# A change to a kernel

A Trainium2 kernel in raw Bass. Each change is traced through the code before it is run; then its result is given, and at the end why.

## The inputs

From the reference program:

~~~python
D_MODEL = 1024
BATCH = 1
SEQ = 256
DEPTH = 2
HEAD_DIM = 64
N_SB_HEADS = 8
N_MOBA_HEADS = 8
N_ATT_HEADS = N_SB_HEADS + N_MOBA_HEADS
ATT_W = N_ATT_HEADS * HEAD_DIM
SB_QBLOCK = 128
MOBA_BLOCK = 256
MOBA_TOPK = 3
MOBA_QBLOCK = 32
N_RET_HEADS = 4
RET_DK = D_MODEL // N_RET_HEADS
RET_DV = 2 * RET_DK
RET_QK_W = N_RET_HEADS * RET_DK
RET_V_W = N_RET_HEADS * RET_DV
RET_CHUNK = 128
D_FF = -(-8 * D_MODEL // 768) * 256
ROPE_THETA = 10000.0
NORM_EPS = 1e-6
GN_EPS = 1e-5
NEG = -1e30
N_EVEN = (DEPTH + 1) // 2
N_ODD = DEPTH // 2
CONV_WIDTH = 512
CONV_GROUPS = 8
CONV_K = 3
MLA_HEADS = 8
MLA_Q_LORA = 256
MLA_KV_LORA = 128
MLA_NOPE = 64
MLA_ROPE = 32
MLA_V = 64
MLA_QK = MLA_NOPE + MLA_ROPE
DIL_PATTERNS = ((128, 1), (512, 4), (2048, 16))
DIL_GROUPS = len(DIL_PATTERNS)
DIL_HEADS = 8
DIL_HEAD_DIM = 64
DIL_WIDTH = DIL_HEADS * DIL_HEAD_DIM
N_BRANCH = 3
Q_BLOCK = 128
EPS = 1e-6
SPLIT_POINTS = tuple(int(v) for v in np.cumsum(SPLIT_SIZES)[:-1])
def setup_inputs(seed=0):
    out = dict(first_inputs(seed))
    for name, value in second_inputs(seed + 1).items():
        if name != "x":
            out[name + "_2"] = value
    return out
def setup_inputs(seed=0):
    import zlib
    import numpy as np
    out = dict(_drawn_inputs(seed))
    spreads = {}
    factors = {'norm_g_2': 2.719,
     'b_gate_2': 2.784,
     'conv_b_2': 6.39,
     'q_a_norm_g_2': 8.0,
     'kv_a_norm_g_2': 8.0,
     'mla_q_norm_g_2': 8.0,
     'mla_k_norm_g_2': 8.0,
     'dil_q_norm_g_2': 8.0,
     'dil_k_norm_g_2': 8.0}
    for name, (base, spread) in spreads.items():
        noise = np.random.default_rng([zlib.crc32(name.encode()), seed]).standard_normal(out[name].shape)
        drawn = base * np.exp(spread * noise) if base else spread * noise
        out[name] = jnp.asarray(drawn.astype(out[name].dtype))
    for name, factor in factors.items():
        out[name] = (out[name] * factor).astype(out[name].dtype)
    return out
~~~

## The kernel

This version passes the check below. Parts that the changes do not touch are left out, as marked.

~~~python
from contextlib import ExitStack
import numpy as np
import concourse.bass as bass
from concourse import mybir
D = 1024
T = 256
P = 128
KT = D // P
HD = 64
D_FF = 2816
FT = D_FF // P
EPS = 1e-6
GN_EPS = 1e-5
MASKED = 1e30
LAYERS2 = 2
# ... lines 16 to 25 left out
N_BLOCKS = B_HYB + LAYERS2 * HYB_BLOCKS
# ... lines 27 to 36 left out
G_END = G_HYB + LAYERS2 * HYB_TILES
# ... lines 38 to 52 left out
N_COLS = C_HYB + LAYERS2 * LC
# ... lines 54 to 100 left out
        self.eng, self.sem, self.n = eng, sem, 0
# ... lines 102 to 105 left out
    def wait(self, n=None):
# ... lines 107 to 113 left out
def build(nc, a, out):
# ... lines 115 to 120 left out
    ctx = ExitStack()
    with ctx:
        def sb(name, shape, dt=fp32, stack=ctx):
            return stack.enter_context(nc.sbuf_tensor(name, shape, dt))
        def sem(name):
            return ctx.enter_context(nc.semaphore(name))
        x = sb("x", [P, KT, T])
        sq = sb("sq", [P, KT, T])
        hb = sb("hb", [P, 24])
        slopes = sb("slopes", [P, 24])
        h = sb("h", [P, KT, 2 * T], f32r)
        silc = sb("silc", [P, 2 * 8])
        raw = sb("raw", [P, 4, 1024])
        whi = sb("whi", [P, 4, 1024], f32r)
        wlo = sb("wlo", [P, 4, 1024], f32r)
        rstd = sb("rstd", [P, T])
        cols = sb("cols", [P, N_COLS])
        lcol = sb("lcol", [P, LC])
        nq = sb("nq", [P, 3])
        mod = sb("mod", [P, 96])
        modA = sb("modA", [P, 8])
        ident = sb("ident", [P, P])
        ones = sb("ones", [P, P])
        mark = sb("mark", [P, HYB_S])
        cmask = sb("cmask", [P, 384])
        G = ctx.enter_context(nc.psum_tensor("G", [P, 2, 512], fp32))
        S = ctx.enter_context(nc.psum_tensor("S", [P, 3, 512], fp32))
        Tp = ctx.enter_context(nc.psum_tensor("Tp", [P, 2, 512], fp32))
        O = ctx.enter_context(nc.psum_tensor("O", [P, 512], fp32))
        first = ExitStack()
        sb("gap_first", [P, 8], stack=first)
        aw = sb("aw", [P, ADA_SLOTS, 1024], stack=first)
        cs = sb("cs", [P, 1024], stack=first)
        silcb = sb("silcb", [P, 8, 32], stack=first)
        att = ExitStack()
        sqk = sb("sqk", [P, 8, T], stack=att)
        mqk = sb("mqk", [P, 8, T], stack=att)
        mro = sb("mro", [P, 8, T], stack=att)
        rtmp = sb("rtmp", [P, 2, T], stack=att)
        vtok = sb("vtok", [P, 2, 1024], stack=att)
        zs = sb("zs", [P, 8, 384], stack=att)
        sp = sb("sp", [P, 8, 384], stack=att)
        pr = sb("pr", [P, 2, 384], stack=att)
        pt = sb("pt", [P, 2, 384], stack=att)
        mn = sb("mn", [P, 2, 2], stack=att)
        rs = sb("rs", [P, 2, 2], stack=att)
        ri = sb("ri", [P, 2, 2], stack=att)
        sb("gap_oh", [P, 40], stack=att)
        oh = sb("oh", [P, KT, 2 * T], f32r, stack=att)
        usum = sb("usum", [P, P], stack=att)
        sbm = sb("sbm", [P, 384], stack=att)
        mcos = sb("mcos", [P, T], stack=att)
        msin = sb("msin", [P, T], stack=att)
        att.close()
        start = ExitStack()
        adaw = sb("adaw", [P, 16, 1024], stack=start)
        adrow = sb("adrow", [P, 2, 512], stack=start)
        start.close()
        ffn = ExitStack()
        ah = sb("ah", [P, FT, 2 * T], f32r, stack=ffn)
        sg = sb("sg", [P, 2, T], stack=ffn)
        af = sb("af", [P, 2, T], stack=ffn)
        ffn.close()
        ret = ExitStack()
        rqk = sb("rqk", [P, 16, T], stack=ret)
        rv = sb("rv", [P, 2, 2048], stack=ret)
        rg = sb("rg", [P, 16, T], stack=ret)
        rp = sb("rp", [P, 2, 384], stack=ret)
        rcos = sb("rcos", [P, T], stack=ret)
        rsin = sb("rsin", [P, T], stack=ret)
        dec = sb("dec", [P, 4, T], stack=ret)
        sb("gap_yr", [P, T], stack=ret)
        yr = sb("yr", [P, 16, 2 * T], f32r, stack=ret)
        vsum = sb("vsum", [P, 4, 2, 2], stack=ret)
        vm4 = sb("vm4", [P, 4, 2], stack=ret)
        ret.close()
        first.close()
# ... lines 198 to 204 stand in the diff
        dv = sb("dv", [P, 2, 1536], stack=second)
        qkT = sb("qkT", [96, 8, 2 * T], stack=second)
        vm = sb("vm", [P, 2, 512], stack=second)
        bz = sb("bz", [P, 4, T], stack=second)
        cz = sb("cz", [P, 4, T], stack=second)
        sn = sb("sn", [P, 2, 1024], stack=second)
        bias = sb("bias", [P, 1024], stack=second)
        pt2 = sb("pt2", [P, 2, 1024], stack=second)
        mn2 = sb("mn2", [P, 2, 2, 3], stack=second)
        mj = sb("mj", [P, 2, 2], stack=second)
        rs2 = sb("rs2", [P, 2, 2], stack=second)
        rj = sb("rj", [P, 2, 2], stack=second)
        hpair = sb("hpair", [P, T], stack=second)
        ua = sb("ua", [P, 2 + T], stack=second)
        at = sb("at", [P, 4, T], stack=second)
        over = ExitStack()
        cF = sb("cF", [P, 3, T], stack=over)
        csq = sb("csq", [P, 3, T], stack=over)
        cr = sb("cr", [P, 2, T], stack=over)
        sb("gap_kpT", [32, T], stack=over)
        kpe = sb("kpe", [P, 2, 32], stack=over)
        qk = sb("qk", [P, 2, 2, 8 * 96], stack=over)
        over.close()
        sb("gap_yh", [P, 16], stack=second)
        yh = sb("yh", [P, 12, 2 * T], f32r, stack=second)
        u = yh[:, 4:12, :]
        s32 = sb("s32", [P, 32], stack=second)
        second.close()
        wuq = sn[:, :, :].rearrange("p a c -> p (a c)")[:, 0:1536].rearrange("p (k n) -> p k n", k=2)
        kpT = ua[0:32, 2:2 + T]
        ra = hpair
# ... lines 236 to 241 stand in the diff
                     ("o_rows", [P, LAYERS2, 2, 96])):
            sb(n, t, stack=mh_stack)
        mh = sb("mh", [P, KT, 2 * T], f32r, stack=mh_stack)
        th = sb("th", [P, 6, T], stack=mh_stack)
        mg = sb("mg", [P, 2, T], stack=mh_stack)
        mh_stack.close()
        sq2 = ExitStack()
        sb("o2_gap", [P, 8], stack=sq2)
        for n, t in (("o2_dist", [P, 1024]), ("o2_bones", [P, P]), ("o2_lcs", [P, 2, 2, 16]),
                     ("o2_rows", [P, LAYERS2, 2, 96]), ("o2_dqk", [P, 24, T]), ("o2_dv", [P, 2, 1536])):
            sb(n, t, stack=sq2)
        qks = sb("qks", [P, 2, 2, 8 * 96], stack=sq2)
        sq2.close()
        w_raw = [sem(f"w_raw{i}") for i in range(4)]
        w_hi, w_lo = sem("w_hi"), sem("w_lo")
        blk_done = sem("blk_done")
        tok_done = sem("tok_done")
        slot_free = [sem(f"slot_free{i}") for i in range(4)]
        sq_ready = sem("sq_ready")
        sq_summed = sem("sq_summed")
        ss_done = sem("ss_done")
        ln_done = sem("ln_done")
        rstd_ready = sem("rstd_ready")
        t_ready = sem("t_ready")
        hi_ready = sem("hi_ready")
        h_ready = sem("h_ready")
        s_done, s_free = sem("s_done"), sem("s_free")
        t_done, t_free = sem("t_done"), sem("t_free")
        o_done, o_free = sem("o_done"), sem("o_free")
        o_hi = sem("o_hi")
        in_c, in_ones = sem("in_c"), sem("in_ones")
        in_x, in_cols, in_const, in_att = sem("in_x"), sem("in_cols"), sem("in_const"), sem("in_att")
        in_ret, in_hyb, in_small = sem("in_ret"), sem("in_hyb"), sem("in_small")
        ada_first = [sem(f"ada_first{i}") for i in range(8)]
        ada_raw = [sem(f"ada_raw{i}") for i in range(ADA_SLOTS)]
        ada_done = sem("ada_done")
        rows_done, rows_copied = sem("rows_done"), sem("rows_copied")
        cols_done, vec_ready, gain_done = sem("cols_done"), sem("vec_ready"), sem("gain_done")
        silu_col = sem("silu_col")
        silu_c = sem("silu_c")
        cs_wide, cs_copied = sem("cs_wide"), sem("cs_copied")
        rope_ready = sem("rope_ready")
        sb_ln, sb_sp, sb_a = sem("sb_ln"), sem("sb_sp"), sem("sb_a")
        p_ready, pn_ready = sem("p_ready"), sem("pn_ready")
        ah_hi, ah_ready = sem("ah_hi"), sem("ah_ready")
        r_sc, r_pt, r_o, r_of = sem("r_sc"), sem("r_pt"), sem("r_o"), sem("r_of")
        r_sq, r_added, r_norm, r_y, r_hi, r_lo = (sem(n) for n in ("r_sq", "r_added", "r_norm", "r_y", "r_hi", "r_lo"))
        rv_mean, rv_ready = sem("rv_mean"), sem("rv_ready")
# ... lines 290 to 295 stand in the diff
        tanh_ready = sem("tanh_ready")
        a_ready = sem("a_ready")
        y_hi, y_lo = sem("y_hi"), sem("y_lo")
        half_done = sem("half_done")
        m_ready, m_hi, m_lo = sem("m_ready"), sem("m_hi"), sem("m_lo")
        lcol_ready = sem("lcol_ready")
        gain0_ready = sem("gain0_ready")
        u_hi, u_lo = sem("u_hi"), sem("u_lo")
        sqf_ready, sqf_summed = sem("sqf_ready"), sem("sqf_summed")
        ra_ready, mf_ready, mf_root = sem("ra_ready"), sem("mf_ready"), sem("mf_root")
        cs_scaled, csq_ready, z_ready = sem("cs_scaled"), sem("csq_ready"), sem("z_ready")
        dve_own, act_own, pool_own = sem("dve_own"), sem("act_own"), sem("pool_own")
        stored = sem("stored")
        def gslot(g):
            return G[:, g % 2, 0:T]
        def entry_gain(l, k):
            c = C_HYB + LC + L_NORM + k
            return cols[:, c:c + 1] if l else gain0[:, k:k + 1]
        def first_tile(b):
# ... lines 315 to 320 stand in the diff
        @block.sync
        def _(sp_):
            sp_.dma_start(silc[:, 0:8], a["c"]).then_inc(in_c, 16)
            sp_.dma_start(cs[0:1, :], a["crow"]).then_inc(in_c, 16)
            sp_.dma_start(ones[:, :], a["ones"]).then_inc(in_ones, 16)
            sp_.dma_start(x[:, :, :], a["x"]).then_inc(in_x, 16)
            sp_.dma_start(cols[:, :], a["cols"]).then_inc(in_cols, 16)
            for q in range(8):
                if q == 4:
                    for n in range(4):
                        sp_.dma_start(raw[:, n, :], a["w"][n]).then_inc(w_raw[n], 16)
                sp_.dma_start(adaw[:, 2 * q:2 * q + 2, :], a["ada"][2 * q:2 * q + 2].rearrange("r p c -> p r c"))\
                   .then_inc(ada_first[q], 16)
            for dst, name in ((usum, "usum"), (sbm, "sbm"), (mcos, "mcos"), (msin, "msin")):
                sp_.dma_start(dst[:, :], a[name]).then_inc(in_att, 16)
            for dst, name in ((ident, "ident"), (cmask, "cmask"), (slopes, "slopes")):
                sp_.dma_start(dst[:, :], a[name]).then_inc(in_const, 16)
            with sp_.Fori(1, N_BLOCKS // 4) as t:
                for s in range(4):
                    sp_.wait_ge(w_lo, t * 4 - 3 + s)
                    sp_.dma_start(raw[:, s, :], a["w"][t * 4 + s]).then_inc(w_raw[s], 16)
            for m in range(1, KT, 2):
                for g in (G_END - KT + m - 1, G_END - KT + m):
                    sp_.wait_ge(slot_free[g % 4], taken(g))
                sp_.dma_start(out[:, m - 1:m + 1, :], x[:, m - 1:m + 1, :]).then_inc(stored, 16)
            sp_.wait_ge(stored, 16 * KT // 2)
        @block.gpsimd
        def _(pool):
            pool.wait_ge(ada_first[7], 16)
            for r in range(ADA_LATER):
                if r >= ADA_SLOTS:
# ... lines 352 to 363 stand in the diff
                    pool.wait_ge(s_free, L1_S + l * HYB_S + (score_uses(8 + k // 3) - 2 + k % 3 if j >= 3 else 0))
                    c = 8 * grp + head
                    w = DIST[grp].stop - DIST[grp].start
                    pool.tensor_tensor(bias[:, DIST[grp]], dist[:, DIST[grp]], slopes[:, c:c + 1].broadcast_to([P, w]),
                                       ALU.mult).then_inc(bias_ready, 1)
        @block.tensor
        def _(pe):
            def run(b, g, n_out, k_of, moving, b4=0, g4=0, each_k=None, half=None):
                t = 0
                for m in range(n_out):
                    if g + m >= 2:
                        pe.wait_ge(slot_free[(g + m - 2) % 4], taken(g + m - 2) + g4)
                    o = gslot(g + m)
                    for k in range(k_of):
                        c = t % 8
                        slot = (b + t // 8) % 4
                        if c == 0:
                            pe.wait_ge(w_lo, b + t // 8 + 1 + 4 * b4)
                        if each_k is not None and m == 0:
                            each_k(k)
                        mv = moving(m, k)
                        wh, wl = whi[:, slot, c * P:(c + 1) * P], wlo[:, slot, c * P:(c + 1) * P]
                        pe.matmul(o, wh, mv[:, 0:T], start=(k == 0), stop=False)
                        pe.matmul(o, wh, mv[:, T:2 * T], start=False, stop=False)
                        ins = pe.matmul(o, wl, mv[:, 0:T], start=False, stop=(k == k_of - 1))
                        t += 1
                        if t % 8 == 0:
                            ins.then_inc(blk_done, 1)
                        elif half is not None and k == k_of - 1:
                            ins.then_inc(half, 1)
                assert t % 8 == 0
            def run_late(b, g, k_of, early, moving, each_k, b4=0, g4=0):
                ended, told = set(), 0
                for m, ks in ((0, range(early)), (1, range(early)), (0, range(early, k_of)), (1, range(early, k_of))):
                    o = gslot(g + m)
                    if ks[0] == 0:
                        pe.wait_ge(slot_free[(g + m - 2) % 4], taken(g + m - 2) + g4)
                    for k in ks:
                        n, c = (m * k_of + k) // 8, k % 8
                        slot = (b + n) % 4
                        if c == 0:
                            pe.wait_ge(w_lo, b + n + 1 + 4 * b4)
                        if m == 0:
                            each_k(k)
                        mv = moving(m, k)
                        wh, wl = whi[:, slot, c * P:(c + 1) * P], wlo[:, slot, c * P:(c + 1) * P]
                        pe.matmul(o, wh, mv[:, 0:T], start=(k == 0), stop=False)
                        pe.matmul(o, wh, mv[:, T:2 * T], start=False, stop=False)
                        ins = pe.matmul(o, wl, mv[:, 0:T], start=False, stop=(k == k_of - 1))
                        if c == 7:
                            ended.add(n)
                            new = 0
                            while told in ended:
                                told, new = told + 1, new + 1
                            if new:
                                ins.then_inc(blk_done, new)
                n = 2 * k_of // 8
                run(b + n, g + 2, 6, k_of, moving, b4=b4, g4=g4)
            def run_tokens(b, g, j, b4=0, g4=0, by_parity=False):
                for jj, tt in {0: ((0, 0), (0, 1)), 1: ((1, 0), (1, 1)), 2: ((2, 0),), 3: ((3, 0), (2, 1), (3, 1))}[j]:
                    slot = (b + jj) % 4
                    o = G[:, (g + tt) % 2, :]
                    if jj == 0:
                        pe.wait_ge(slot_free[(g + tt - 2) % 4], taken(g + tt - 2) + g4)
                        pe.wait_ge(slot_free[(g + tt) % 4], taken(g + tt - 4) + g4)
                    if tt == 0:
                        pe.wait_ge(w_lo, b + jj + 1 + 4 * b4)
                    for kk in range(2):
                        k = 2 * jj + kk
                        if by_parity:
                            hh, hl = even_odd(h[:, k, 0:T])[:, tt, :], even_odd(h[:, k, T:2 * T])[:, tt, :]
                        else:
                            hh, hl = h[:, k, tt * P:(tt + 1) * P], h[:, k, T + tt * P:T + (tt + 1) * P]
                        wh, wl = whi[:, slot, kk * 512:(kk + 1) * 512], wlo[:, slot, kk * 512:(kk + 1) * 512]
                        pe.matmul(o, hh, wh, start=(k == 0), stop=False)
                        pe.matmul(o, hl, wh, start=False, stop=False)
# ... lines 440 to 444 left out
            def run_two(b, g, base, b4=0, g4=0, src=None, ready=None):
                src = h if src is None else src
                hi_, lo_ = (hi_ready, h_ready) if ready is None else ready
# ... lines 448 to 451 left out
                for k in range(KT):
                    pe.wait_ge(hi_, base + k + 1)
# ... lines 454 to 458 left out
                for n in range(2):
                    for k in range(KT):
                        if n == 0:
                            pe.wait_ge(lo_, base + k + 1)
# ... lines 463 to 482 left out
            def sum_squares(base, k):
                pe.wait_ge(sq_ready, base + k + 1)
                ins = pe.matmul(S[:, 2, 0:T], ones[:, :], sq[:, k, :], start=(k == 0), stop=(k == KT - 1))
                if k == KT - 1:
                    ins.then_inc(ss_done, 1)
            def sum_of_squares(n):
                pe.wait_ge(sq_summed, n)
                pe.matmul(S[:, 2, 0:T], ones[:, :], sq[:, 0, :], start=True, stop=False)
                keep_busy(2, S[:, 0, :])
                pe.wait_ge(sq_ready, 8 * n + KT)
                pe.matmul(S[:, 2, 0:T], ones[:, :], sq[:, KT - 1, :], start=False, stop=True).then_inc(ss_done, 1)
                keep_busy(8, S[:, 0, :])
            def ada_rows(half, vec):
                if half:
                    pe.wait_ge(rows_copied, vec + 1)
                for kk in range(2):
                    q = 4 * half + 2 * vec + kk
                    pe.wait_ge(ada_first[q], 16)
                    for j in range(4):
                        ins = pe.matmul(Tp[32 * j:32 * j + 32, vec, :], silcb[:, 4 * kk + j, :],
# ... lines 503 to 542 left out
            def transposes_p(src):
                slot = use_t()
                for j in range(3):
                    ins = pe.transpose(Tp[:, slot, j * P:(j + 1) * P], src[:, j * P:(j + 1) * P], ident[:, :])
                ins.then_inc(t_done, 1)
# ... lines 548 to 572 left out
            keep_busy(8, Tp[:, 0, :])
# ... lines 574 to 641 left out
            def ffn(b, g, n):
                run_two(b, g, 8 * n)
                run(b + 2, g + 2, 2, 8, of_h)
                with pe.Fori(1, FT // 2) as i:
# ... lines 646 to 676 left out
            def ret_sum(hh):
                slot = use_t()
                pe.wait_ge(r_added, hh + 1)
                pe.matmul(Tp[:, slot, 0:T], ones[:, :], sq[:, 4, :], start=True, stop=True).then_inc(t_done, 1)
# ... lines 681 to 695 left out
            run_late(B_RET_O, G_RET_O, 16, 12, lambda m, k: yr[:, k, :], lambda k: pe.wait_ge(r_lo, k // 4 + 1))
            sum_of_squares(3)
            ffn(B_FFN1, G_FFN1, 3)
            down(B_DOWN1, G_DOWN1, 1)
            for l in range(LAYERS2):
                b4, g4 = l * (HYB_BLOCKS // 4), l * (HYB_TILES // 4)
                s_ring = Ring(3, L1_S + l * HYB_S)
                t_ring = Ring(2, L1_T + l * HYB_T)
                o_ring = Ring(1, L1_O + l * HYB_O)
                t_base = L1_T + l * HYB_T
                def use_s():
                    slot, freed, _ = s_ring.next()
                    pe.wait_ge(s_free, freed)
                    return slot
                def use_t():
                    slot, freed, _ = t_ring.next()
                    pe.wait_ge(t_free, freed)
                    return slot
                def to_keys(src, at_cols):
                    slot = use_t()
                    for j, c in enumerate(at_cols):
                        ins = pe.transpose(Tp[:, slot, j * P:(j + 1) * P], src[:, c:c + P], ident[:, :])
                    ins.then_inc(t_done, 1)
                def block1(j):
                    run(B_HYB + j, G_HYB + j, 1, 8, of_h, b4=b4, g4=g4)
                def block_u(j):
                    run(B_HYB + j, G_HYB + j, 1, 8, lambda m, k: u[:, k, :], b4=b4, g4=g4)
                def entry_sums():
                    pe.wait_ge(sq_summed, 4 + l)
                    pe.wait_ge(sq_ready, 8 * (5 + l))
                    pe.matmul(S[:, 2, 0:T], ones[:, :], sq[:, 0, :], start=True, stop=False)
                    ins = pe.matmul(S[:, 2, 0:T], ones[:, :], sq[:, KT - 1, :], start=False, stop=True)
                    if l == 0:
                        pe.wait_ge(sqf_summed, 1)
                        pe.wait_ge(sqf_ready, 8)
                        pe.matmul(S[:, 1, 0:T], ones[:, :], sqf[:, 0, :], start=True, stop=False)
                        ins = pe.matmul(S[:, 1, 0:T], ones[:, :], sqf[:, KT - 1, :], start=False, stop=True)
                    ins.then_inc(ss_done, 1)
                run_two(B_HYB, G_HYB, l * 8, b4, g4, u, (u_hi, u_lo))
                entry_sums()
                for j in range(2, 8):
                    block_u(j)
                def lora_sums(tiles):
                    pe.wait_ge(csq_ready, l + 1)
                    slot = use_t()
                    for k in tiles:
                        ins = pe.matmul(Tp[:, slot, 0:T], ones[:, :], csq[:, k, :], start=(k == tiles[0]),
                                        stop=(k == tiles[-1]))
                    ins.then_inc(t_done, 1)
                def rotary_key():
                    slot = use_t()
                    for j in range(2):
                        ins = pe.matmul(Tp[:, slot, 32 * j:32 * j + 32], kpT[:, j * P:(j + 1) * P], ident[0:32, 0:32],
                                        start=True, stop=True)
                    ins.then_inc(t_done, 1)
                def mla_projections():
                    pe.wait_ge(cn_ready, l + 1)
                    pe.wait_ge(in_small, l * 32 + 32)
                    for tt in range(2):
                        for half in range(2):
                            slot = use_s()
                            for k in range(2):
                                ins = pe.matmul(S[:, slot, 0:384], cF[:, k, tt * P:(tt + 1) * P],
                                                wuq[:, k, 384 * half:384 * half + 384], start=(k == 0), stop=(k == 1))
                            ins.then_inc(s_done, 1)
                    for half in range(2):
                        for tt in range(2):
                            slot = use_s()
                            pe.matmul(S[:, slot, :], cF[:, 2, tt * P:(tt + 1) * P], wkv[:, 512 * half:512 * half + 512],
                                      start=True, stop=True).then_inc(s_done, 1)
                def mla_transposes(hh):
                    slot = use_t()
                    pe.wait_ge(qk_ready, l + 1)
                    for n in range(2):
                        for tt in range(2):
                            ins = pe.transpose(Tp[0:96, slot, (2 * n + tt) * P:(2 * n + tt + 1) * P],
                                               qk[:, n, tt, 96 * hh:96 * hh + 96], ident[:, :])
# ... lines 773 to 780 stand in the diff
                        run(B_HYB + H_DQ, G_HYB + H_DQ, 1, 8, of_h, b4=b4, g4=g4,
                            each_k=lambda k: pe.wait_ge(h_ready, 32 + l * 8 + k + 1))
                    else:
                        block1(H_DQ + j)
                    if j >= 1:
                        d_sums(j - 1)
                    if j == 1:
                        lora_sums((0, 1))
                    if j == 2:
                        lora_sums((2,))
                    if j == 3:
                        rotary_key()
                    if j == 5:
                        mla_projections()
                    if j >= 19:
                        mla_transposes(j - 19)
                for j in range(12):
                    run_tokens(B_HYB + H_DV + j // 4 * 4, G_HYB + H_DV + j // 4 * 4, j % 4, b4, g4, by_parity=True)
                    if j == 0:
                        d_sums(23)
                    if j < 3:
                        mla_transposes(5 + j)
                def mla_scores(i):
                    slot = use_s()
                    q, kk = qkT[:, i, 0:T], qkT[:, i, T:2 * T]
                    pe.matmul(S[:, slot, 0:P], q[:, 0:P], kk[:, 0:P], start=True, stop=True)
                    pe.matmul(S[:, slot, P:384], q[:, P:T], kk, start=True, stop=True).then_inc(s_done, 1)
                def dil_scores(head, between):
                    p, e = head // 2, head % 2
                    for part, units in enumerate((((3 * p + 2 * e, 0, 1), (3 * p + 2 * e, 64, 2)), ((3 * p + 1, 64 * e, 0),))):
                        if part:
                            between()
                        slots = [use_s() for _ in units]
                        for qt in range(2):
                            for slot, (t, o, grp) in zip(slots, units):
                                tile = slice(qt * P, (qt + 1) * P)
                                ins = pe.matmul(S[:, slot, PLACES[grp][qt][0]], dqk[o:o + 64, t, tile],
                                                dqk[o:o + 64, 12 + t, tile if grp else slice(0, T)], start=True, stop=True)
                                if qt:
                                    ins.then_inc(s_done, 1)
                def third_group(i):
                    if i > 8:
                        to_keys(sn[:, (i - 1) % 2, :], WEIGHT_TILES[1])
                def pair_outs(p):
                    _, freed, _ = o_ring.next()
                    pe.wait_ge(o_free, freed)
                    last = 2 * p + 1
                    n = last + 1 if last < 8 else 8 + 2 * (last - 7)
                    pe.wait_ge(t_free, t_base + (HYB_T - 24 + n))
                    for grp in range(1 if last < 8 else 3):
                        for kt in range(2):
                            for e in range(2):
                                i = 2 * p + e
                                to = O[64 * e:64 * e + 64, 0:T]
                                if i < 8:
                                    to, v = to[:, P * kt:T], vm[:, kt, 64 * i:64 * i + 64]
                                    w = pt2[:, e, T * kt:T + P * kt]
                                elif grp == 0:
                                    v, w = dv[:, kt, 64 * (i - 8):64 * (i - 7)], pt2[:, e, 512 + T * kt:512 + T * (kt + 1)]
                                else:
                                    c = T * (grp - 1) + P * kt
                                    to, v = to[:, P * kt:P * kt + P], dv[:, kt, 512 * grp + 64 * (i - 8):512 * grp + 64 * (i - 7)]
                                    w = pt2[:, e, c:c + P]
                                ins = pe.matmul(to, v, w, start=(grp == 0 and kt == 0),
                                                stop=(grp == (0 if last < 8 else 2) and kt == 1))
                    ins.then_inc(o_done, 1)
                for i in range(17):
                    if i == 0:
                        block1(BESIDE[0][0])
                        for g in range(G_HYB + H_CZ - 4, G_HYB + H_CZ):
                            pe.wait_ge(slot_free[g % 4], taken(g) + g4)
                        pe.wait_ge(t_free, t_base + (HYB_T - 24))
                        pe.wait_ge(d_norm, l * 24 + 24)
                    if i < 8:
                        mla_scores(i)
                    elif i < 16:
# ... lines 857 to 881 left out
        def _(act):
# ... lines 883 to 889 left out
            def square_x(k):
                act.activation(sq[:, k, :], x[:, k, :], ACT.Square).then_inc(sq_ready, 1)
# ... lines 892 to 896 left out
            def norm_hi(base_t, base_h, shift):
                for k in range(KT):
                    act.wait_ge(t_ready, base_t + k + 1)
                    if shift is None:
                        ins = act.activation(h[:, k, 0:T], sq[:, k, :], ACT.Copy)
                    else:
                        ins = act.activation(h[:, k, 0:T], sq[:, k, :], ACT.Identity, bias=mod[:, shift + k:shift + k + 1])
                    ins.then_inc(hi_ready, 1)
            t_ring = Ring(2)
            def evac_t(dst, n=384, scale=1.0):
                slot, _, done = t_ring.next()
                act.wait_ge(t_done, done)
                act.activation(dst, Tp[:, slot, 0:n], ACT.Copy, scale=scale).then_inc(t_free, 1)
# ... lines 910 to 926 left out
            for half in range(2):
                for vec in range(2):
# ... lines 929 to 931 left out
                    act.activation(adrow[:, vec, :], Tp[:, vec, :], ACT.Copy).then_inc(rows_copied, 1)
# ... lines 933 to 937 left out
                for k in range(4 * half, 4 * half + 4):
                    act.wait_ge(t_ready, k + 1)
                    act.activation(h[:, k, 0:T], sq[:, k, :], ACT.Identity, bias=mod[:, k:k + 1]).then_inc(hi_ready, 1)
# ... lines 941 to 1016 left out
            def ffn(b, g):
                with act.Fori(0, FT // 2) as i:
# ... lines 1019 to 1037 left out
            def ret_part(hh, part):
                if part == 1:
# ... lines 1040 to 1043 left out
                    act.activation(sq[:, 4:8, :], out4, ACT.Square).then_inc(r_sq, 1)
                    if hh:
                        act.wait_ge(r_lo, hh)
                    act.activation(sq[:, 0:4, :], out4, ACT.Copy).then_inc(r_of, 1)
                elif part == 3:
                    slot, _, done = t_ring.next()
                    act.preload_act_table_set(LNEXP)
                    act.wait_ge(t_done, done)
                    act.activation(rstd[:, :], Tp[:, slot, 0:T], ACT.Ln, bias=GN_EPS, scale=1.0 / 512).then_inc(t_free, 1)
# ... lines 1053 to 1055 left out
                    act.activation(yr[:, 4 * hh:4 * hh + 4, 0:T], sq[:, 0:4, :], ACT.Copy).then_inc(r_hi, 1)
# ... lines 1057 to 1096 left out
            for l in range(LAYERS2):
# ... lines 1098 to 1100 left out
                def wait_t():
                    slot, _, done = t_ring.next()
                    act.wait_ge(t_done, done)
# ... lines 1104 to 1116 left out
                def norm_tiles(ks):
                    for k in ks:
                        act.wait_ge(t_ready, 32 + l * 8 + k + 1)
                        act.activation(h[:, k, 0:T], sq[:, k, :], ACT.Copy).then_inc(hi_ready, 1)
# ... lines 1121 to 1151 left out
                def lora_root(n, width):
                    slot = wait_t()
                    act.activation(cr[:, n, :], Tp[:, slot, 0:T], ACT.Ln, bias=EPS, scale=1.0 / width).then_inc(t_free, 1)
                    act.wait_ge(t_free, L1_T + l * HYB_T + t_ring.n)
                    act.activation(cr[:, n, :], cr[:, n, :], ACT.Exp, scale=-0.5).then_inc(c_ready, 1)
                def rotary_key():
                    slot = wait_t()
                    act.activation(kpe[:, :, :], Tp[:, slot, 0:64].rearrange("p (j c) -> p j c", j=2),
                                   ACT.Copy).then_inc(t_free, 1)
                def d_root(j):
# ... lines 1162 to 1164 left out
                    act.activation(at[:, j % 2, :], Tp[:, slot, 0:T], ACT.Ln, bias=EPS, scale=1.0 / HD).then_inc(t_free, 1)
                    act.wait_ge(t_free, L1_T + l * HYB_T + t_ring.n)
                    act.activation(at[:, j % 2, :], at[:, j % 2, :], ACT.Exp, scale=-0.5).then_inc(d_rs, 1)
                def qk_across(hh):
                    slot = wait_t()
                    act.activation(qkT[:, hh, :], Tp[0:96, slot, :], ACT.Copy).then_inc(t_free, 1)
                for j in range(24):
                    done(H_DQ + j)
                    dq = even_odd(gslot(G_HYB + H_DQ + j))
                    act.activation(sq[:, j % 8, :].rearrange("p (two i) -> p two i", two=2), dq, ACT.Square).then_inc(d_sq, 1)
# ... lines 1175 to 1193 left out
                for j in range(12):
# ... lines 1195 to 1206 left out
                    if 1 <= j <= 4:
                        act.wait_ge(z_ready, l * 4 + j)
                        act.activation(sq[:, j - 1, :], bz[:, j - 1, :], ACT.Tanh, scale=0.5).then_inc(tanh_ready, 1)
# ... lines 1210 to 1224 left out
                def head_block(j):
                    done(j)
                    t, kind = (j - H_A) // 4, (j - H_A) % 4
                    if j < H_A:
                        act.activation(cz[:, j - H_CZ, :], gslot(G_HYB + j), ACT.Tanh, scale=0.5).then_inc(tanh_ready, 1)
# ... lines 1230 to 1234 left out
                for i in range(18):
# ... lines 1236 to 1247 left out
                    if 1 <= i <= 16:
                        for c0, c1 in ((0, 384),) if i <= 8 else ((0, 512), (512, 1024)):
                            slot = wait_t()
                            act.activation(pt2[:, (i - 1) % 2, c0:c1], Tp[:, slot, 0:c1 - c0], ACT.Copy).then_inc(t_free, 1)
# ... lines 1252 to 1276 left out
        def _(dve):
            chain = Chain(dve, dve_own)
            def lo(n, r4=0):
                s = n % 4
                dve.wait_ge(w_hi, n + 1 + 4 * r4)
                dve.tensor_tensor(wlo[:, s, :], raw[:, s, :], whi[:, s, :], ALU.subtract).then_inc(w_lo, 1)
# ... lines 1283 to 1295 left out
            def norm(n_rstd, base_t, base_h, gain, shift, then_lo=()):
                dve.wait_ge(rstd_ready, n_rstd)
                for k in range(KT):
                    dve.scalar_tensor_tensor(out=sq[:, k, :], in0=x[:, k, :], scalar=gain(k), in1=rstd[:, :],
                                             op0=ALU.mult, op1=ALU.mult).then_inc(t_ready, 1)
                for k in range(KT):
                    dve.wait_ge(hi_ready, base_h + k + 1)
                    if shift is None:
                        ins = dve.tensor_tensor(h[:, k, T:2 * T], sq[:, k, :], h[:, k, 0:T], ALU.subtract)
                    else:
                        ins = dve.scalar_tensor_tensor(out=h[:, k, T:2 * T], in0=sq[:, k, :], scalar=shift(k),
                                                       in1=h[:, k, 0:T], op0=ALU.add, op1=ALU.subtract)
# ... lines 1308 to 1319 left out
            for half in range(2):
# ... lines 1321 to 1330 left out
                for k in range(k0, k0 + 4):
                    dve.scalar_tensor_tensor(out=sq[:, k, :], in0=x[:, k, :], scalar=modA[:, k:k + 1], in1=rstd[:, :],
# ... lines 1333 to 1337 left out
                for k in range(k0, k0 + 4):
                    dve.wait_ge(hi_ready, k + 1)
                    dve.scalar_tensor_tensor(out=h[:, k, T:2 * T], in0=sq[:, k, :], scalar=mod[:, k:k + 1],
                                             in1=h[:, k, 0:T], op0=ALU.add, op1=ALU.subtract).then_inc(h_ready, 1)
# ... lines 1342 to 1344 left out
            def rope_moba(n):
# ... lines 1346 to 1354 left out
                chain.link(dve.tensor_tensor(RA, RA, rtmp[:, :, :], ALU.subtract))
# ... lines 1356 to 1362 left out
            def minus_sums(hh):
                slot = wait_s()
                dve.tensor_tensor(zs[:, hh, :], zs[:, hh, :], S[:, slot, 0:384], ALU.subtract).then_inc(s_free, 1)
            def o_split(p):
                dve.wait_ge(o_hi, p + 1)
                o = (p + 4) % 8
                dve.tensor_tensor(oh[:, o, T:2 * T], att_out(p), oh[:, o, 0:T], ALU.subtract).then_inc(o_free, 1)
            def moba_minima(i):
                slot = wait_s()
                if i >= 2:
                    dve.wait_ge(t_done, 0 + i - 1)
# ... lines 1374 to 1414 left out
            def x_update(b, n_blocks, g, ends, gate, scale=None, last=False, later=()):
                norms[0] += 1
                dve.wait_ge(ada_done, 8 * gate + 8 - 16)
                def add_squares(m):
# ... lines 1419 to 1421 left out
                    ins = dve.tensor_tensor(sq[:, 0, :], sq[:, 0, :], sq[:, m, :], ALU.add)
# ... lines 1423 to 1445 left out
            def ffn(b, g, later=()):
                for i in range(FT // 2):
                    for q in range(2):
# ... lines 1449 to 1456 left out
                        dve.tensor_tensor(ah[:, i * 2 + q, T:2 * T], af[:, q, :], ah[:, i * 2 + q, 0:T],
                                          ALU.subtract).then_inc(ah_ready, 1)
# ... lines 1459 to 1465 left out
            def rope_ret(n):
# ... lines 1467 to 1470 left out
                dve.tensor_tensor(sq[:, 0:4, :], A, sin, ALU.mult)
                chain.link(dve.tensor_tensor(sq[:, 4:8, :], B, sin, ALU.mult))
                dve.tensor_tensor(A, A, cos, ALU.mult)
                chain.link(dve.tensor_tensor(B, B, cos, ALU.mult))
                dve.tensor_tensor(A, A, sq[:, 4:8, :], ALU.subtract)
                dve.tensor_tensor(B, B, sq[:, 0:4, :], ALU.add).then_inc(rope_ready, 1)
                dve.wait_ge(rope_ready, 3 + n)
            def ret_part(hh, part):
# ... lines 1479 to 1482 left out
                elif part == 2:
                    dve.wait_ge(r_sq, hh + 1)
                    chain.link(dve.tensor_tensor(sq[:, 4:6, :], sq[:, 4:6, :], sq[:, 6:8, :], ALU.add))
                    dve.tensor_tensor(sq[:, 4, :], sq[:, 4, :], sq[:, 5, :], ALU.add).then_inc(r_added, 1)
                elif part == 3:
                    dve.wait_ge(r_norm, hh + 1)
                    for m in range(4):
                        c = C_RETGN + 4 * hh + m
                        ins = dve.scalar_tensor_tensor(out=sq[:, m, :], in0=sq[:, m, :], scalar=cols[:, c:c + 1],
                                                       in1=rstd[:, :], op0=ALU.mult, op1=ALU.mult)
                    chain.link(ins)
                    dve.tensor_tensor(sq[:, 0:4, :], sq[:, 0:4, :], rg[:, 4 * hh:4 * hh + 4, :], ALU.mult).then_inc(r_y, 1)
                    dve.wait_ge(r_hi, hh + 1)
                    dve.tensor_tensor(yr[:, 4 * hh:4 * hh + 4, T:2 * T], sq[:, 0:4, :], yr[:, 4 * hh:4 * hh + 4, 0:T],
                                      ALU.subtract).then_inc(r_lo, 1)
# ... lines 1498 to 1520 left out
            def entry_low(l, m):
                dve.wait_ge(u_hi, 8 * l + m + 1)
                dve.scalar_tensor_tensor(out=u[:, m, T:2 * T], in0=x[:, m, :], scalar=entry_gain(l, m), in1=u[:, m, 0:T],
                                         op0=ALU.mult, op1=ALU.subtract).then_inc(u_lo, 1)
            def entry_add(l, m):
                sets = [(sq, sq_ready, 8 * (4 + l), sq_summed)]
# ... lines 1527 to 1562 left out
            for l in range(LAYERS2):
# ... lines 1564 to 1576 left out
                dve.tensor_copy(lcol[:, :], cols[:, C_HYB:].rearrange("p (l c) -> p l c", l=LAYERS2)[:, l, :])\
# ... lines 1578 to 1582 left out
                def norm_tiles(ks):
                    for k in ks:
                        dve.scalar_tensor_tensor(out=sq[:, k, :], in0=x[:, k, :], scalar=entry_gain(l, k), in1=rstd[:, :],
                                                 op0=ALU.mult, op1=ALU.mult).then_inc(t_ready, 1)
                def norm_low(ks):
                    for k in ks:
                        dve.wait_ge(hi_ready, 32 + l * 8 + k + 1)
                        dve.tensor_tensor(h[:, k, T:2 * T], sq[:, k, :], h[:, k, 0:T], ALU.subtract).then_inc(h_ready, 1)
# ... lines 1591 to 1628 left out
                def z_gate(n):
                    dve.wait_ge(z_ready, l * 4 + n + 1)
                    dve.wait_ge(tanh_ready, l * 12 + n + 1)
                    dve.scalar_tensor_tensor(out=bz[:, n, :], in0=sq[:, n, :], scalar=1.0, in1=bz[:, n, :],
# ... lines 1633 to 1669 left out
                def mla_rope(n):
# ... lines 1671 to 1680 left out
                    dve.tensor_tensor(x1, x1, t2, ALU.subtract)
# ... lines 1682 to 1686 left out
                def d_norm_tile(j):
                    dve.wait_ge(d_rs, l * 24 + j + 1)
# ... lines 1689 to 1692 left out
                for j in range(24):
# ... lines 1694 to 1704 left out
                    if j == 12:
                        dve.wait_ge(in_hyb, 64)
# ... lines 1707 to 1746 left out
                def y_split(idx, src):
                    y_n[0] += 1
                    dve.wait_ge(y_hi, l * 12 + y_n[0])
                    dve.tensor_tensor(yh[:, idx, T:2 * T], src, yh[:, idx, 0:T], ALU.subtract).then_inc(y_lo, 1)
                def head_block(j):
                    n = G_HYB + j
                    if j < H_A:
                        dve.wait_ge(tanh_ready, l * 12 + (4 + j - H_CZ + 1))
                        freed(dve.scalar_tensor_tensor(out=cz[:, j - H_CZ, :], in0=cz[:, j - H_CZ, :], scalar=1.0,
# ... lines 1756 to 1781 left out
                def pair_gate(p):
                    z = bz[:, p, :] if p < 4 else cz[:, p - 4, :]
# ... lines 1784 to 1806 left out
                for mm in range(4):
                    for q in range(6):
# ... lines 1809 to 1833 left out
                        if q in (3, 5):
                            m = 2 * mm + q // 4
                            dve.wait_ge(m_hi, l * 8 + m + 1)
                            dve.scalar_tensor_tensor(out=mh[:, m, T:2 * T], in0=mg[:, m % 2, :], scalar=0.5,
                                                     in1=mh[:, m, 0:T], op0=ALU.mult, op1=ALU.subtract).then_inc(m_lo, 1)
# ... lines 1839 to 1848 left out
def tables():
# ... lines 1850 to 1866 left out
    t["bones"] = np.kron(np.eye(2), np.ones((64, 64))).astype(f)
    def angles(d):
        inv = f(10000.0) ** (-np.arange(0, d, 2, dtype=f) / f(d))
        return (np.arange(T, dtype=f)[:, None] * inv[None, :]).astype(f)
# ... lines 1871 to 1894 left out
def lay_out(i):
# ... lines 1896 to 1911 left out
    for l in range(LAYERS2):
# ... lines 1913 to 1933 left out
    for l in range(LAYERS2):
# ... lines 1935 to 1938 left out
    kv = i["w_ukv_2"].reshape(LAYERS2, P, 8, 2, 64).transpose(0, 1, 3, 2, 4).reshape(LAYERS2, P, 1024)
    return {
        "w": w, "ada": ada, "cols": np.concatenate(cols, axis=1), "c": columns(i["c"]), "crow": i["c"].reshape(1, D),
        "x": i["x"][0].T.reshape(KT, P, T).transpose(1, 0, 2),
        "rows": np.broadcast_to(rows[None], (P, LAYERS2, 2, 96)),
        "uq": i["w_uq_2"].reshape(LAYERS2, 2, P, 768).transpose(0, 2, 1, 3), "ukv": kv,
# ... lines 1945 to 1959 left out
~~~

## The check

Each version is built for the chip and then run in the instruction-level simulator with its race detector on. The run must end, and the outputs must be finite and agree with the reference within bounds. A version can fail by a data race, a semaphore race, a deadlock, NaN or inf, wrong values, a read of memory that it has not written, or a refusal by the build. The simulator fills memory that was never written with NaN and refuses most reads of bytes that still belong to an earlier tile. The race detector takes semaphore waits and drains, with what follows from them, as order. Queue order serves between TensorE's matmuls and transposes, except in the row-tile case below; on another engine it does not order a compute instruction's write after an earlier compute instruction's read, whatever the distance. It also counts as data races, when nothing orders them, two engines on one PSUM bank and 32-partition quadrant, reads included; two matmuls from different row tiles of one tiling mode into one bank and quadrant; and two Pool instructions in which different Q7 cores both read or both write the same 16 partitions, the cores being counted from each operand's start partition. A wait on an engine's compute instruction covers its earlier compute instructions. Most reads of SBUF or PSUM bytes last written under another tensor's name are refused, padding included.

## Change 1, to the kernel above

~~~diff
--- before.py
+++ after.py
@@ -198,7 +198,7 @@
         second = ExitStack()
         sb("gap_second", [P, 8], stack=second)
         dist = sb("dist", [P, 1024], stack=second)
-        bones = sb("bones", [P, P], stack=second)
+        bones = sb("bones", [P, P], f32r, stack=second)
         lcs = sb("lcs", [P, 2, 2, 16], stack=second)
         rows = sb("rows", [P, LAYERS2, 2, 96], stack=second)
         dqk = sb("dqk", [P, 24, T], stack=second)
@@ -236,6 +236,14 @@
         gain0 = silc[:, 0:8]
         sqf = sn[:, :, :].rearrange("p a c -> p (a c)")[:, 0:KT * T].rearrange("p (k n) -> p k n", k=KT)
         wkv = pt2[:, :, :].rearrange("p a c -> p (a c)")[:, 0:1024]
+        sqr_stack = ExitStack()
+        sb("r_gap", [P, 8], stack=sqr_stack)
+        for n, t in (("r_dist", [P, 1024]), ("r_bones", [P, P]), ("r_lcs", [P, 2, 2, 16]), ("r_rows", [P, LAYERS2, 2, 96]),
+                     ("r_dqk", [P, 24, T]), ("r_dv", [P, 2, 1536]), ("r_qkT", [P, 8, 2 * T]), ("r_vm", [P, 2, 512]),
+                     ("r_bz", [P, 4, T])):
+            sb(n, t, stack=sqr_stack)
+        sqr = sb("sqr", [P, 2, 2 * T], f32r, stack=sqr_stack)
+        sqr_stack.close()
         mh_stack = ExitStack()
         sb("o_gap", [P, 8], stack=mh_stack)
         for n, t in (("o_dist", [P, 1024]), ("o_bones", [P, P]), ("o_lcs", [P, 2, 2, 16]),
@@ -290,6 +298,7 @@
         c_ready, cn_ready = sem("c_ready"), sem("cn_ready")
         qk_in, qk_sq, qk_ss, qk_rs, qk_ready = (sem(n) for n in ("qk_in", "qk_sq", "qk_ss", "qk_rs", "qk_ready"))
         d_sq, d_rs, d_norm = sem("d_sq"), sem("d_rs"), sem("d_norm")
+        d_sq_hi, d_sq_lo = sem("d_sq_hi"), sem("d_sq_lo")
         mj_ready = sem("mj_ready")
         bias_ready = sem("bias_ready")
         weights_ready = sem("weights_ready")
@@ -315,6 +324,8 @@
             return gslot(b) if b < 2 else S[:, b - 2, 0:T]
         def att_out(p):
             return O[:, 0:T] if p < 5 else S[:, p - 5, 0:T]
+        def square_part(j, n):
+            return sqr[:, j % 2, n * T:(n + 1) * T]
         def taken(g, r4=0):
             return g // 4 + 1 + r4
         block = ctx.enter_context(nc.Block())
@@ -352,12 +363,21 @@
                     pool.wait_ge(ada_done, r - ADA_SLOTS + 1)
                 pool.dma_start(aw[:, r % ADA_SLOTS, :], a["ada"][16 + r]).then_inc(ada_raw[r % ADA_SLOTS], 16)
             pool.wait_ge(t_ready, 33)
-            pool.dma_start(bones[:, :], a["bones"]).then_inc(in_hyb, 16)
+            pool.dma_start(cz[:, 0, 0:P], a["bones"]).then_inc(in_hyb, 16)
             pool.dma_start(dist[:, :], a["dist"]).then_inc(in_hyb, 16)
             pool.dma_start(lcs[:, :, :, :], a["lcs"]).then_inc(in_hyb, 16)
             pool.dma_start(rows[:, :, :, :], a["rows"]).then_inc(in_hyb, 16)
             pool.wait_ge(in_hyb, 64)
-            with pool.Fori(0, LAYERS2) as l:
+            pool.tensor_copy(bones[:, :], cz[:, 0, 0:P])
+            for l in range(LAYERS2):
+                for j in range(24):
+                    pool.wait_ge(d_sq, l * 24 + j + 1)
+                    if j >= 2:
+                        pool.wait_ge(d_rs, l * 24 + j - 1)
+                    hi_, lo_ = (square_part(j, n) for n in range(2))
+                    pool.tensor_copy(hi_, sq[:, j % 8, :]).then_inc(d_sq_hi, 1)
+                    pool.wait_ge(d_sq_hi, l * 24 + j + 1)
+                    pool.tensor_tensor(lo_, sq[:, j % 8, :], hi_, ALU.subtract).then_inc(d_sq_lo, 1)
                 for j in range(24):
                     head, grp = j // 3, ORDER[j % 3]
                     k = j - 3
@@ -773,8 +793,9 @@
                     ins.then_inc(t_done, 1)
                 def d_sums(j):
                     slot = use_t()
-                    pe.wait_ge(d_sq, l * 24 + j + 1)
-                    pe.matmul(Tp[:, slot, 0:T], bones[:, :], sq[:, j % 8, :], start=True, stop=True).then_inc(t_done, 1)
+                    pe.wait_ge(d_sq_lo, l * 24 + j + 1)
+                    pe.matmul(Tp[:, slot, 0:T], bones[:, :], square_part(j, 0), start=True, stop=False)
+                    pe.matmul(Tp[:, slot, 0:T], bones[:, :], square_part(j, 1), start=False, stop=True).then_inc(t_done, 1)
                 pe.wait_ge(in_hyb, 64)
                 for j in range(24):
                     if j == 0:
~~~

### Trace

1. Inventory, in the diff's order.
- `bones` becomes f32r, shape unchanged.
- A stack of `r_*` placeholders puts `sqr` [P, 2, 512] f32r at a chosen address in the second region.
- Semaphores `d_sq_hi` and `d_sq_lo` are new.
- `square_part(j, n)` names half n of slot j%2 of `sqr`.
- Pool: the bones DMA lands in `cz[:, 0, 0:P]`, then `pool.tensor_copy(bones[:, :], cz[:, 0, 0:P])` fills `bones`. The `Fori` over layers becomes a Python loop with 24 copy and subtract pairs ahead of the bias loop.
- PE: `d_sums` waits on `d_sq_lo` and issues two f32r matmuls into `Tp[:, slot, 0:T]`.

2. Where does `sqr` lie? In fp32 elements per partition, the second stack runs gap 8, dist 1024, bones 128, lcs 64, rows 384, dqk 6144, dv 3072, qkT 4096, vm 1024, bz 1024, then cz. The `r_*` list has the same counts, with `r_qkT` on P partitions at the same per-partition size. Both sums are 16968, so `sqr` starts where `cz` starts. Its 2 x 512 = 1024 elements equal cz's 4 x 256. `square_part(0, 0)` is elements 0..255 of `cz`, and `cz[:, 0, 0:P]` is elements 0..127. The staging bytes therefore lie inside the first hi slot.

3. Are the operands legal? `bones` and `sqr` are both f32r in the matmul, and the kernel already multiplies f32r by f32r. The DMA target `cz` is fp32, so the DMA does not cast; the rounding happens in the Pool copy. All Pool operands are SBUF, so the rule in the Trainium skill's PSUM page that GpSimd cannot touch PSUM is kept. The two matmuls use start/stop as True/False and False/True, one group of 256 columns.

4. Is `bones` written before PE reads it? PE's `pe.wait_ge(in_hyb, 64)` now covers only the DMAs, and the copy follows them. The first read is `d_sums(0)`, called at j == 1 after `pe.wait_ge(d_sq_lo, l * 24 + j + 1)`, value 1. That increment sits on a Pool subtract issued after the bones copy, and a wait on an engine's compute instruction covers its earlier compute instructions. The read is ordered.

5. Is the staging DMA itself safe? It follows `pool.wait_ge(t_ready, 33)`, the first tile of the fifth norm. The FFN buffers that might share these addresses were last used before that; their exact base depends on `ADA_SLOTS`, which is left out. The copy reads after `pool.wait_ge(in_hyb, 64)`, four DMAs of 16, so all landed, and the bytes were last written under the name `cz`.

6. Trips of the Pool loop, l = 0.
- j = 0 waits `d_sq` >= 1, writes `sqr[:, 0, 0:256]` (hi, `d_sq_hi` = 1), waits `d_sq_hi` >= 1, and writes `sqr[:, 0, 256:512]` (lo, `d_sq_lo` = 1).
- j = 1 does the same in slot 1 with `d_sq` >= 2.
- j = 2 waits `d_sq` >= 3 and `d_rs` >= 1, then reuses slot 0. `d_rs` = 1 comes after ACT saw `t_done` for `d_sums(0)`, which waited for `d_sq_lo` 1, so both PE's read and the lo subtract's read of slot 0 are finished.
- j = 23 waits `d_rs` >= 22, which frees slot 1 from j = 21.
- For l = 1, j = 0 has no `d_rs` wait, but `d_sq` >= 25 comes from ACT in the next layer, beyond the previous layer's use of `cz`.

Within a trip the read of hi after its write has its own wait. The slot rotation holds.

7. What of the very first hi write against the bones copy? The sequence on Pool is `pool.tensor_copy(bones[:, :], cz[:, 0, 0:P])`, with no increment, then `pool.wait_ge(d_sq, 1)`, then `pool.tensor_copy(hi_, sq[:, 0, :])` into `sqr[:, 0, 0:256]`. The first reads elements 0..127 of the region; the last writes elements 0..255. This is a write after an earlier read on one non-TensorE queue, which queue order does not order under the detector's terms. The GPSIMD page of the Trainium skill likewise says that an instruction's completion gates what waits on its semaphore and does not hold back the next Pool instruction.

8. Does `d_sq` >= 1 imply that the copy finished? It is incremented by ACT's Square of `gslot(G_HYB + H_DQ)`, which depends on PE's projection. PE waits for `in_hyb` 64, weight blocks and h. Of these, `in_hyb` is raised by DMAs before the copy. No increment is attached to the bones copy, and the first later Pool increment is `d_sq_hi` on the conflicting write itself. No drain stands between them. In time the copy would nearly surely be finished, but no edge says so. The two accesses are unordered.

9. Remaining places. Is `sq[:, j % 8, :]` rewritten while Pool reads it? At j = 8 ACT rewrites tile 0; ACT's `d_root` for tile 0 waits on `t_done`, which followed `d_sq_lo` 1, so Pool's two reads are covered wherever that root comes earlier. The exact place of the call is left out. Later `cz` writes by ACT in `head_block` come after the 24 roots, the last of which follows PE's `d_sums(23)`.

10. Deadlock? Pool at j needs `d_sq` j+1 and `d_rs` j-1; PE's `d_sums(j)` needs only `d_sq_lo` j+1. Step j therefore depends on step j-2 and the cycle does not close. The bias loop now starts after the 24 pairs, before the score phase, whose `d_norm` wait comes later than them as well.

11. Weighing: slot rotation, layout and dtypes hold. The one fault is the unordered pair in step 7, the read of `cz[:, 0, 0:P]` against the write of `sqr[:, 0, 0:T]`. It is a property of the order graph, present on every schedule. The forecast is a data race on SBUF reported at the first hi copy of layer 0.

Verdict before the run: it fails with a data race (chance of passing: 12 in 100).

### Result

The version failed with a data race.

~~~text
RaceCondition: Single-core race (core 0)
WRITE(sqr) without proper synchronization with prior op READ(cz) which is Pool instruction #89, but this WRITE is only synchronized with Pool instructions through #4.
Prior Instruction I-298 :  PL TensorCopy wait:S[in_hyb]>=64 out=[dt.float32r@bones_set:[[128, 128], [1, 128]]] in=[dt.float32@cz_set:[[1024, 128], [1, 128]]] 
Current Instruction I-300 :  PL TensorCopy wait:S[d_sq]>=1 out=[dt.float32r@sqr_set:[[1024, 128], [1, 256]]] in=[dt.float32@sq_set:[[2048, 128], [1, 256]]]  update:S[d_sq_hi]++1
~~~

## Trying a fix

Step 7 found it: I-298, Pool #89, is the `bones` copy reading `cz[:, 0, 0:P]`; I-300 is the first hi copy into `sqr`, synchronized only through #4. The bones copy needs its own increment and a Pool wait before that write.

~~~diff
--- before.py
+++ after.py
@@ -300,4 +300,5 @@
         d_sq, d_rs, d_norm = sem("d_sq"), sem("d_rs"), sem("d_norm")
         d_sq_hi, d_sq_lo = sem("d_sq_hi"), sem("d_sq_lo")
+        bones_ready = sem("bones_ready")
         mj_ready = sem("mj_ready")
         bias_ready = sem("bias_ready")
@@ -369,5 +370,6 @@
             pool.dma_start(rows[:, :, :, :], a["rows"]).then_inc(in_hyb, 16)
             pool.wait_ge(in_hyb, 64)
-            pool.tensor_copy(bones[:, :], cz[:, 0, 0:P])
+            pool.tensor_copy(bones[:, :], cz[:, 0, 0:P]).then_inc(bones_ready, 1)
+            pool.wait_ge(bones_ready, 1)
             for l in range(LAYERS2):
                 for j in range(24):
~~~

The copy raises `bones_ready` to 1 and Pool waits for that before any write of `sqr`, so the read of `cz` is finished first. The wait depends only on the copy in front of it and cannot close a cycle. One more semaphore is used. What remains is a fault hidden behind the first: reuse of `sq` tiles, the layer-to-layer reuse of `cz`, or a left-out wait. Chance of passing: 82 in 100.

The patched version passed the check.

The pass confirms that ordering the bones copy before the first hi write was enough in the simulator, and it shows no second fault; the patched version was not run on a chip. The patch adds one edge and leaves the rest of the change in place. Staging in `cz[:, 1, 0:P]` would be another place: its first overwrite already follows the wait for `d_sq_hi` >= 1. That was not run.

## Why change 1 failed

The deciding rule is the check's: off TensorE, queue order does not order a compute instruction's write after an earlier compute instruction's read. Before the change the DMA filled `bones` directly, so Pool neither read a staging copy nor wrote `sqr`, and the wait for `in_hyb` >= 64 was enough.

On a chip, likely only the checker objects (not run): all operands start at partition 0, so each Q7 core touches its own 16 partitions, and the Trainium skill's GPSIMD page has a core start the next instruction only after finishing its share of the last. Its stale-data warning concerns different cores.

The trace in hindsight. Steps 2, 7 and 8 decided it. The recount agrees: 16968 elements before both buffers, 1024 in each, `d_rs` >= 1 at j = 2 and >= 22 at j = 23.

Step 10 is false in "needs only `d_sq_lo` j+1": `d_sums` first calls `use_t()`, which does `pe.wait_ge(t_free, freed)`.

Steps 5, 6 (layer 1's first writes to `sqr` after the previous layer's use of `cz`) and 9 rested partly on left-out lines. Step 8's "nearly surely be finished" was a guess. The patched version's pass settles those doubts for the simulator: layout, slot rotation, `sq` reuse and the absence of a deadlock hold there.

To carry over. When a one-time staging buffer shares bytes with a buffer that the same engine, other than TensorE, writes later, check that the staging read carries an increment which that queue, or something it waits on, awaits before the first overwrite, or that a later increment of that engine awaited by then, or a drain, covers it.
